# A change to a kernel

A Trainium2 kernel in Tile. Each change is traced through the code before it is run; then its result is given, and at the end why.

## The inputs

From the reference program:

~~~python
D_MODEL = 1024
BATCH = 1
SEQ = 1024
DEPTH = 2
HEAD_DIM = 64
D_MIX = D_MODEL
N_Q_HEADS = 8
N_KV_HEADS = 2
GQA_GROUP = N_Q_HEADS // N_KV_HEADS
ATTN_W = N_Q_HEADS * HEAD_DIM
KV_W = N_KV_HEADS * HEAD_DIM
N_SG_HEADS = 4
SG_W = N_SG_HEADS * HEAD_DIM
SG_CHUNK = 128
N_CONV_GROUPS = 4
CONV_W = N_CONV_GROUPS * HEAD_DIM
CONV_K = 3
D_FF = 2816
Q_BLOCK = 128
GRID_W = 64
ROPE_THETA = 10000.0
AXIS_DIM = HEAD_DIM // 2
EPS = 1e-6
PROJ_SPLITS = (ATTN_W, KV_W, KV_W, SG_W, SG_W, CONV_W, CONV_W, CONV_W)
PROJ_W = sum(PROJ_SPLITS)
kernel_name = "hybrid_parallel_heads_encoder"
_drawn_inputs = setup_inputs
def setup_inputs(seed: int = 0) -> dict:
    key = jax.random.key(seed)
    ks = jax.random.split(key, 16)
    f32 = jnp.float32
    nrm = lambda k, shape, s: jax.random.normal(k, shape, f32) * s
    res_scale = (2.0 * DEPTH) ** -0.5
    return {
        "x": jax.random.normal(ks[0], (BATCH, SEQ, D_MODEL), f32),
        "norm1_g": 1.0 + nrm(ks[1], (DEPTH, D_MODEL), 0.02),
        "w_in": nrm(ks[2], (DEPTH, D_MODEL, PROJ_W), D_MODEL ** -0.5),
        "q_norm_g": 1.0 + nrm(ks[3], (DEPTH, HEAD_DIM), 0.02),
        "k_norm_g": 1.0 + nrm(ks[4], (DEPTH, HEAD_DIM), 0.02),
        "sg_norm_g": 1.0 + nrm(ks[5], (DEPTH, SG_W), 0.02),
        "sg_w": nrm(ks[6], (DEPTH, N_SG_HEADS, SG_CHUNK, SG_CHUNK), 0.5 * SG_CHUNK ** -0.5),
        "sg_b": 1.0 + nrm(ks[7], (DEPTH, N_SG_HEADS, SG_CHUNK), 0.1),
        "conv_w": nrm(ks[8], (DEPTH, CONV_K, CONV_W), CONV_K ** -0.5),
        "w_out": nrm(ks[9], (DEPTH, D_MIX, D_MODEL), D_MIX ** -0.5 * res_scale),
        "norm2_g": 1.0 + nrm(ks[10], (DEPTH, D_MODEL), 0.02),
        "ffn_w_up": nrm(ks[11], (DEPTH, D_MODEL, 2 * D_FF), D_MODEL ** -0.5),
        "ffn_conv_w": nrm(ks[12], (DEPTH, CONV_K, 2 * D_FF), CONV_K ** -0.5),
        "ffn_w_down": nrm(ks[13], (DEPTH, D_FF, D_MODEL), D_FF ** -0.5 * res_scale),
    }
def setup_inputs(seed=0):
    import zlib
    import numpy as np
    out = dict(_drawn_inputs(seed))
    spreads = {}
    factors = {'norm1_g': 3.778,
     'q_norm_g': 32.478,
     'k_norm_g': 34.12,
     'sg_norm_g': 40.319,
     'norm2_g': 18.286,
     'sg_b': 4.008}
    for name, (base, spread) in spreads.items():
        noise = np.random.default_rng([zlib.crc32(name.encode()), seed]).standard_normal(out[name].shape)
        drawn = base * np.exp(spread * noise) if base else spread * noise
        out[name] = __import__('jax').numpy.asarray(drawn.astype(out[name].dtype))
    for name, factor in factors.items():
        out[name] = (out[name] * factor).astype(out[name].dtype)
    return out
~~~

## The kernel

This version passes the check below.

~~~python
from contextlib import ExitStack
import concourse.bass as bass
import concourse.tile as tile
from concourse import mybir
from concourse._compat import with_exitstack
from concourse.masks import make_identity
F32 = mybir.dt.float32
F32R = mybir.dt.float32r
AF = mybir.ActivationFunctionType
ALU = mybir.AluOpType
AX = mybir.AxisListType
P = 128
D = 1024
NT = 1024
NB = NT // P
KC = D // P
DFF = 2816
NFF = DFF // P
EPS = 1e-6
C_K, C_SU, C_CB, C_CC, C_CX = 512, 768, 1280, 1536, 1792
FILL = (4.0, 1.5, 3.0)
TAIL = 1
LAG = 2
SLOTS = (0, 1, 3, 4)
QSLOT = 5
CHUNKS = (2, 3, 3, 3)
DW = (("E3", "E4", "E8", "W3"), ("H4", "E3", "E4"), ("H2", "E8", "W3"), ("H4", "E3", "E4"))
DA = ("E0", "E1", "E2", "E5")
DRING = (
    "W1", "W4", "Z0", "Z1", "G0", "G2", "G3", "W2", "E6", "E7", "E9", "G6", "G7", "W0",
    "W5", "G4", "G1", "G5",
)
D_LO = "vpvp"
D_T = "p"
D_SUM = "vvvv"
D_FIN = "vvvvvvvv"
UPRING = ("E5", "E0", "E1", "E2", "E6", "E7", "E9", "G6", "G7")
GK = "W0"
assert 2 * sum(CHUNKS) == NFF
WO_RAW = ("E5", "G1", "G0", "W1")
WO_H = "aaaa"
WO_L = "vpvp"
PRE = 16.0
CW0 = ("E8", "E1", "W0")
KVLEAD = 1
SGB = 3
QT0 = KVLEAD + 7
CWE = ("p", "p")
class Trunk:
    def __init__(self, ctx, tc, ins, out):
        self.tc, self.nc, self.out = tc, tc.nc, out
        self.i = ins
        nc = self.nc
        self.sb = ctx.enter_context(tc.tile_pool(name="sb", bufs=1))
        self.sm = ctx.enter_context(tc.tile_pool(name="sm", bufs=1))
        self.ps = ctx.enter_context(
            tc.tile_pool(name="ps", bufs=2, space=bass.MemoryType.PSUM)
        )
        self.n = 0
        self.ident = self.sm.tile([P, P], F32, tag="ident", name="ident")
        make_identity(nc, self.ident)
        self.identr = self.sm.tile([P, P], F32R, tag="identr", name="identr")
        nc.vector.tensor_copy(self.identr, self.ident)
        self.mhalf = self.sm.tile([P, 8], F32, tag="mhalf", name="mhalf")
        nc.gpsimd.memset(self.mhalf, -0.5)
        self.accn = 0
        self.splitn = 0
    def name(self, s):
        self.n += 1
        return f"{s}_{self.n}"
    def slot(self, tag, shape, dt=F32):
        return self.sb.tile([P] + list(shape), dt, tag=tag, name=self.name(tag))
    def S(self, tag, shape=(1024,), dt=F32):
        return self.slot(tag, shape, dt)
    def small(self, tag, shape, dt=F32, bufs=2):
        return self.sm.tile(list(shape), dt, tag=tag, bufs=bufs, name=self.name(tag))
    def big(self, dt=F32):
        return self.ps.tile([P, 1024], dt, tag="big", bufs=2, name=self.name("big"))
    def acc(self, kind=None, dt=F32):
        if kind is None:
            kind = ("pa", "po", "pa", "pf")[self.accn % 4]
            self.accn += 1
        return self.ps.tile(
            [P, 512], dt, tag=kind, bufs=2 if kind == "pa" else 1, name=self.name(kind)
        )
    def copy(self, eng, out, in_):
        nc = self.nc
        if eng == "a":
            nc.scalar.activation(out, in_, AF.Copy)
        elif eng == "v":
            nc.vector.tensor_copy(out, in_)
        else:
            nc.gpsimd.tensor_scalar(
                out=out, in0=in_, scalar1=1.0, scalar2=1.0, op0=ALU.mult, op1=ALU.mult
            )
    def split(self, h, l, src, eh, el):
        self.copy(eh, h, src)
        e = self.nc.vector if el == "v" else self.nc.gpsimd
        e.tensor_tensor(out=l, in0=src, in1=h.bitcast(F32), op=ALU.subtract)
    def rstd(self, ss, n, width=1, tag=""):
        ms = self.small("ms" + tag, [P, width], bufs=2)
        self.nc.gpsimd.tensor_scalar(
            out=ms, in0=ss, scalar1=1.0 / n, scalar2=EPS, op0=ALU.mult, op1=ALU.add
        )
        r = self.small("rs" + tag, [P, width], bufs=3)
        self.nc.gpsimd.tensor_tensor(out=r, in0=ms, in1=self.mhalf[:, 0:width], op=ALU.pow)
        return r
    def mm3(self, out, lh, ll, rh, rl, start, stop):
        mm = self.nc.tensor.matmul
        mm(out, lh, rh, start=start, stop=False)
        mm(out, lh, rl, start=False, stop=False)
        mm(out, ll, rh, start=False, stop=stop)
    def wpiece(self, src, raw, h, l, eh="p", el="p"):
        sh = list(src.shape[1:])
        w = self.S(raw, sh)
        self.nc.sync.dma_start(w, src)
        th, tl = self.S(h, sh, F32R), self.S(l, sh, F32R)
        self.split(th, tl, w, eh, el)
        return th, tl
    def consts(self, L):
        nc, i = self.nc, self.i
        raw = self.S("W4", [2, P])
        nc.gpsimd.memset(raw, 0.0)
        fw = i["ffn_conv_w"][L]
        for k in range(2):
            nc.sync.dma_start(
                raw[44 * k : 44 * k + 44, 0, :], fw[k].rearrange("(m c) -> m c", c=P)
            )
        nc.sync.dma_start(raw[0:44, 1, :], fw[2].rearrange("(m c) -> m c", c=P))
        nc.sync.dma_start(
            raw[88:94, 0, :], i["conv_w"][L].rearrange("k (j c) -> (k j) c", c=P)
        )
        nc.sync.dma_start(raw[94:98, 0, :], i["sg_b"][L])
        pt = self.acc()
        for j in range(2):
            nc.tensor.transpose(pt[:, j * P : (j + 1) * P], raw[:, j, :], self.ident)
        cst = self.small("cst", [P, 172], bufs=1)
        nc.vector.tensor_copy(cst, pt[:, 0:172])
        self.cst = cst
        half = self.small("csth", [P, 3, 22], bufs=1)
        for k, o in enumerate((22, 66, 150)):
            nc.vector.tensor_scalar_mul(half[:, k, :], cst[:, o : o + 22], 0.5)
        self.csth = half
        gs = self.small("gs", [P, 384], bufs=1)
        nc.sync.dma_start(gs[:, 0:64], i["q_norm_g"][L].partition_broadcast(P))
        nc.sync.dma_start(gs[:, 64:128], i["k_norm_g"][L].partition_broadcast(P))
        nc.sync.dma_start(gs[:, 128:384], i["sg_norm_g"][L].partition_broadcast(P))
        self.gs = gs
    def fcw(self, m, k):
        if m >= NFF:
            return self.csth[:, k, m - NFF : m - NFF + 1]
        o = (0, 44, 128)[k] + m
        return self.cst[:, o : o + 1]
    def ropetabs(self):
        nc = self.nc
        cs = self.S("W4", [2, 8, 64])
        nc.sync.dma_start(cs[:, 0], self.i["cos_tab"].rearrange("(b p) c -> p b c", p=P))
        nc.sync.dma_start(cs[:, 1], self.i["sin_tab"].rearrange("(b p) c -> p b c", p=P))
        res = []
        for n, tag in ((0, "Z0"), (1, "Z1")):
            g = self.gs[:, n * 64 : n * 64 + 64]
            if n == 0:
                g2 = self.small("gq", [P, 64], bufs=1)
                nc.vector.tensor_scalar_mul(g2, g, 0.125)
                g = g2
            t = self.slot(tag, [2, 8, 64])
            nc.vector.tensor_tensor(
                out=t[:, 0], in0=cs[:, 0], in1=g.unsqueeze(1).to_broadcast([P, 8, 64]),
                op=ALU.mult,
            )
            gv = g.rearrange("p (x s f) -> p x s f", x=2, s=2)
            tv = t[:, 1].rearrange("p b (x s f) -> p b x s f", x=2, s=2)
            sv = cs[:, 1].rearrange("p b (x s f) -> p b x s f", x=2, s=2)
            for x in range(2):
                for s in range(2):
                    nc.vector.tensor_tensor(
                        out=tv[:, :, x, s, :],
                        in0=sv[:, :, x, s, :],
                        in1=gv[:, x, 1 - s, :].unsqueeze(1).to_broadcast([P, 8, 16]),
                        op=ALU.mult,
                    )
            res.append(t)
        self.qtab, self.ktab = res
    def load_g(self, g, tag):
        t = self.slot(tag, [D])
        self.nc.sync.dma_start(t, g.partition_broadcast(P))
        return t
    def alloc_hT(self):
        tags = [p[hl] for hl in range(2) for p in self.hreg]
        return [self.slot(t, [KC, 512], F32R) for t in tags]
    def norm_a(self, b, xt, g, tags):
        nc = self.nc
        xs = self.S(tags[b % 2])
        ss = self.small("ss", [P, 1], bufs=4)
        nc.scalar.activation(xs, xt, AF.Square, accum_out=ss)
        r = self.rstd(ss, D, tag="x")
        nc.vector.scalar_tensor_tensor(
            out=xs, in0=xt, scalar=r, in1=g, op0=ALU.mult, op1=ALU.mult
        )
        return xs
    def norm_b(self, b, xs, hT):
        nc = self.nc
        pt = self.big()
        for k in range(KC):
            nc.tensor.transpose(
                pt[:, k * P : (k + 1) * P], xs[:, k * P : (k + 1) * P], self.ident
            )
        h, l = hT[b // 4], hT[2 + b // 4]
        s = slice((b % 4) * P, (b % 4 + 1) * P)
        pv = pt.rearrange("p (k t) -> p k t", k=KC)
        self.nc.scalar.activation(h[:, :, s], pv, AF.Copy)
        nc.vector.tensor_tensor(
            out=l[:, :, s], in0=pv, in1=h[:, :, s].bitcast(F32), op=ALU.subtract
        )
    def hblk(self, hT, b, k):
        s = slice((b % 4) * P, (b % 4 + 1) * P)
        return hT[b // 4][:, k, s], hT[2 + b // 4][:, k, s]
    def tok_mm(self, acc, hT, b, W, kper):
        for k in range(KC):
            lh, ll = self.hblk(hT, b, k)
            wh, wl = W[k // kper]
            self.mm3(acc, lh, ll, wh[:, k % kper, :], wl[:, k % kper, :], k == 0, k == KC - 1)
    def chan_mm_steps(self, acc, hT, half, W):
        wh, wl = W
        mm = self.nc.tensor.matmul
        for k in range(KC):
            h, l = hT[half][:, k, :], hT[2 + half][:, k, :]
            for j, (a, b) in enumerate(((wh, h), (wh, l), (wl, h))):
                mm(acc, a[:, k, :], b, start=k + j == 0, stop=k == KC - 1 and j == 2)
                if k < KC - 1 or j < 2:
                    yield
    def chan_mm(self, acc, hT, half, W):
        wh, wl = W
        for k in range(KC):
            self.mm3(
                acc, wh[:, k, :], wl[:, k, :], hT[half][:, k, :], hT[2 + half][:, k, :],
                k == 0, k == KC - 1,
            )
    def w_cols(self, L, c0, n):
        return self.i["w_in"][L][:, c0 : c0 + n].rearrange("(k p) c -> p k c", p=P)
    def load_wsv(self, L, js=range(4)):
        v = self.w_cols(L, C_SU, 512)
        raws = ("E8", "E9", "G6", "W0") if L == 0 else ("E8", "E9", "E8", "E9")
        for j in js:
            self.wsv[j] = self.wpiece(
                v[:, 2 * j : 2 * j + 2, :], raws[j], f"E{j}", f"E{4 + j}",
                *(("a", "v") if L == 0 and j % 2 == 0 else ("p", "p")),
            )
    def susv(self, L, b, hT):
        nc = self.nc
        if b % 4 == 0:
            self.su[b // 4] = self.S(f"G{b // 4}", [4, 256])
            self.vnh[b // 4] = self.S(f"G{2 + b // 4}", [4, 256], F32R)
            self.vnl[b // 4] = self.S(f"G{4 + b // 4}", [4, 256], F32R)
        acc = self.acc()
        self.tok_mm(acc, hT, b, self.wsv, 2)
        nc.scalar.activation(self.su[b // 4][:, b % 4, :], acc[:, 0:256], AF.Copy)
        vn = self.S("W5", [256])
        ss = self.small("ssv", [P, 1], bufs=2)
        nc.scalar.activation(vn, acc[:, 256:512], AF.Square, accum_out=ss)
        r = self.rstd(ss, 256, tag="v")
        nc.vector.scalar_tensor_tensor(
            out=vn, in0=acc[:, 256:512], scalar=r, in1=self.gs[:, 128:384],
            op0=ALU.mult, op1=ALU.mult,
        )
        self.split(self.vnh[b // 4][:, b % 4, :], self.vnl[b // 4][:, b % 4, :], vn, "p", "p")
    def load_sgw(self, L):
        nc = self.nc
        ws = self.S("W4", [4, P])
        nc.sync.dma_start(ws, self.i["sg_w"][L].rearrange("h p q -> p h q"))
        pt = self.acc()
        for h in range(4):
            nc.tensor.transpose(pt[:, h * P : (h + 1) * P], ws[:, h, :], self.ident)
        t = self.S("W2", [2, 4, P], F32R)
        pv = pt.rearrange("p (h q) -> p h q", h=4)
        nc.scalar.activation(t[:, 0], pv, AF.Copy)
        nc.vector.tensor_tensor(out=t[:, 1], in0=pv, in1=t[:, 0].bitcast(F32), op=ALU.subtract)
        self.wst = t
    def sg_half(self, half):
        nc = self.nc
        for h in range(4):
            acc = self.acc()
            av = acc[:, 0:256].rearrange("p (n c) -> p n c", c=64)
            cs = slice(h * 64, h * 64 + 64)
            self.mm3(
                av, self.wst[:, 0, h, :], self.wst[:, 1, h, :],
                self.vnh[half][:, :, cs], self.vnl[half][:, :, cs], True, True,
            )
            u = self.su[half][:, :, cs]
            nc.vector.scalar_tensor_tensor(
                out=u, in0=av, scalar=self.cst[:, 94 + h : 95 + h], in1=u,
                op0=ALU.add, op1=ALU.mult,
            )
        B = self.S(("E2", "W2")[half], [2, 512])
        for kc in range(2):
            acc = self.acc()
            for n in range(4):
                nc.tensor.transpose(
                    acc[:, n * P : (n + 1) * P],
                    self.su[half][:, n, kc * P : (kc + 1) * P], self.ident,
                )
            nc.scalar.activation(B[:, kc, :], acc, AF.Copy)
        self.mB[half] = B
    def conv3(self, t, u, w):
        nc = self.nc
        nc.scalar.activation(t, u, AF.Copy, scale=w[1])
        nc.vector.scalar_tensor_tensor(
            out=t[:, 1:NT], in0=u[:, 0 : NT - 1], scalar=w[0], in1=t[:, 1:NT],
            op0=ALU.mult, op1=ALU.add,
        )
        nc.vector.scalar_tensor_tensor(
            out=t[:, 0 : NT - 1], in0=u[:, 1:NT], scalar=w[2], in1=t[:, 0 : NT - 1],
            op0=ALU.mult, op1=ALU.add,
        )
    def cw_load(self, L, c0, n):
        return self.wpiece(
            self.w_cols(L, c0, P), "E5" if n else CW0[0], ("G6", "G7")[n % 2] if n else CW0[1],
            ("W0", "W3")[n % 2] if n else CW0[2], *(CWE if n == 0 else ("p", "p")),
        )
    def conv_steps(self, L, hT):
        nc = self.nc
        order = [(j, c) for j in range(2) for c in (C_CC, C_CX, C_CB)]
        self.mC = [None, None]
        W = {0: self.cw_load(L, order[0][1], 0)}
        for n, (j, c) in enumerate(order):
            if n + 1 < len(order):
                j2, c2 = order[n + 1]
                W[n + 1] = self.cw_load(L, c2 + j2 * P, n + 1)
            if c == C_CC:
                cc = self.S("G1")
            elif c == C_CX:
                t = self.mC[j] = self.S(("Z0", "Z1")[j])
            for half in range(2):
                s = slice(half * 512, half * 512 + 512)
                pm = self.acc("pf")
                yield from self.chan_mm_steps(pm, hT, half, W[n])
                if c == C_CC:
                    nc.scalar.activation(cc[:, s], pm, AF.Copy)
                elif c == C_CX:
                    nc.vector.tensor_tensor(out=cc[:, s], in0=pm, in1=cc[:, s], op=ALU.mult)
                    if half == 1:
                        w = [self.cst[:, 88 + 2 * k + j : 89 + 2 * k + j] for k in range(3)]
                        self.conv3(t, cc, w)
                else:
                    nc.vector.tensor_tensor(out=t[:, s], in0=pm, in1=t[:, s], op=ALU.mult)
                yield
    def load_kvw(self, L):
        v = self.w_cols(L, C_K, 256)
        self.kvw = [
            self.wpiece(v[:, 4 * j : 4 * j + 4, :], ("E8", "E9")[j], ("G6", "G7")[j],
                        ("W0", "W3")[j], "a", "v")
            for j in range(2)
        ]
    def load_qw(self, L):
        v = self.w_cols(L, 0, 512)
        h, l = (self.slot(t, [KC, 512], F32R) for t in self.xreg)
        for j in range(4):
            raw = self.S(("E8", "E9")[j % 2], [2, 512])
            self.nc.sync.dma_start(raw, v[:, 2 * j : 2 * j + 2, :])
            s = slice(2 * j, 2 * j + 2)
            self.split(h[:, s], l[:, s], raw, "pa"[j % 2], "pv"[j % 2])
        self.qw = [(h, l)]
    def rope(self, dst, acc, nh, tab, b, tmp):
        nc = self.nc
        w = nh * 64
        a3 = acc[:, 0:w].rearrange("p (h c) -> p h c", c=64)
        t1 = tmp[:, 0, 0:w].rearrange("p (h c) -> p h c", c=64)
        t2 = tmp[:, 1, 0:w].rearrange("p (h c) -> p h c", c=64)
        nc.scalar.activation(t2, a3, AF.Square)
        ss = self.small("ssq", [P, 8], bufs=2)
        nc.vector.tensor_reduce(out=ss[:, 0:nh], in_=t2, op=ALU.add, axis=AX.X)
        r = self.rstd(ss[:, 0:nh], 64, nh)
        C = tab[:, 0, b, :].unsqueeze(1).to_broadcast([P, nh, 64])
        nc.vector.tensor_tensor(out=t1, in0=a3, in1=C, op=ALU.mult)
        a5 = acc[:, 0:w].rearrange("p (g s f) -> p g s f", s=2, f=16)
        t5 = tmp[:, 1, 0:w].rearrange("p (g s f) -> p g s f", s=2, f=16)
        S = tab[:, 1, b, :].rearrange("p (x s f) -> p x s f", s=2, f=16)
        for s in range(2):
            for x in range(2):
                nc.vector.tensor_tensor(
                    out=t5[:, x::2, s, :], in0=a5[:, x::2, 1 - s, :],
                    in1=S[:, x, s, :].unsqueeze(1).to_broadcast([P, nh, 16]), op=ALU.mult,
                )
        nc.vector.tensor_tensor(out=t1, in0=t1, in1=t2, op=ALU.add)
        nc.gpsimd.tensor_tensor(
            out=dst.rearrange("p (h c) -> p h c", c=64), in0=t1,
            in1=r.unsqueeze(2).to_broadcast([P, nh, 64]), op=ALU.mult,
        )
    def kv_block(self, b, hT):
        nc = self.nc
        if b % 4 == 0:
            for g in range(2):
                self.kT[g][b // 4] = self.S(("E9", "W1", "W4", "W5")[2 * g + b // 4], [2, 512], F32R)
            self.V[b // 4] = self.S(("E3", "E4")[b // 4], [4, 2, 2, 64], F32R)
        acc = self.acc("pa")
        self.tok_mm(acc[:, 0:256], hT, b, self.kvw, 4)
        av = acc[:, 128:256].rearrange("p (g c) -> p g c", c=64)
        V = self.V[b // 4]
        nc.scalar.activation(V[:, b % 4, :, 0, :], av, AF.Copy)
        nc.vector.tensor_tensor(
            out=V[:, b % 4, :, 1, :], in0=av, in1=V[:, b % 4, :, 0, :].bitcast(F32),
            op=ALU.subtract,
        )
        kr = self.small("kr", [P, 128], bufs=2)
        if b == 0:
            self.ktmp = self.S("E5", [4, 2, 128])
        tmp = self.ktmp[:, b % 4]
        self.rope(kr, acc, 2, self.ktab, b, tmp)
        if b == 0:
            self.kcat = self.S("E0", [2, 2, 2, 2, 64], F32R)
        kc = self.kcat[:, b % 2]
        k3 = kr.rearrange("p (g c) -> p g c", c=64)
        kb = k3.unsqueeze(2).to_broadcast([P, 2, 2, 64])
        self.split(kc[:, :, 0], kc[:, :, 1], kb, "a", "v")
        pt = self.acc(("po", "pf")[b % 2], dt=F32R)
        kf = kc.rearrange("p g l d c -> p (g l) (d c)")
        for j in range(4):
            nc.tensor.transpose(pt[:, j * P : (j + 1) * P], kf[:, j, :], self.identr)
        for g in range(2):
            nc.scalar.activation(
                self.kT[g][b // 4][:, :, (b % 4) * P : (b % 4 + 1) * P],
                pt[:, g * 256 : g * 256 + 256].rearrange("p (l t) -> p l t", l=2), AF.Copy,
            )
    def q_block(self, b, hT):
        if b % 2 == 0:
            self.q[b // 2] = self.S(f"G{2 + b // 2}", [2, 512])
        acc = self.big()[:, 0:512]
        self.tok_mm(acc, hT, b, self.qw, 8)
        tmp = self.S(f"E{6 + b % 2}", [2, 512])
        self.rope(self.q[b // 2][:, b % 2, :], acc, 8, self.qtab, b, tmp)
    def q_transpose(self, b):
        nc = self.nc
        q = self.q[b // 2][:, b % 2, :]
        pt = self.big()[:, 0:512]
        for j in range(4):
            nc.tensor.transpose(
                pt[:, j * P : (j + 1) * P], q[:, j * P : (j + 1) * P], self.ident
            )
        pv = pt.rearrange("p (j t) -> p j t", j=4)
        qT = self.S("G0", [4, 2, P], F32R)
        for e in range(2):
            src = pv[64 * e : 64 * e + 64]
            h = qT[0:64, :, e, :]
            nc.scalar.activation(h, src, AF.Copy)
            nc.vector.tensor_tensor(
                out=qT[64:128, :, e, :], in0=src, in1=h.bitcast(F32), op=ALU.subtract
            )
        self.qT = qT.rearrange("p j e t -> p (j e) t")
    def ring(self):
        self.phn += 1
        return f"E{6 + self.phn % 3}"
    def att_scores(self, u, r, pu):
        nc = self.nc
        g = u % 2
        S = self.big()
        for half in range(2):
            o = S[:, half * 512 : half * 512 + 512]
            q = self.qT[:, 4 * g + r, :]
            nc.tensor.matmul(o, q, self.kT[g][half][:, 0, :], start=True, stop=False)
            nc.tensor.matmul(o, q, self.kT[g][half][:, 1, :], start=False, stop=True)
        nm = self.small("nm", [P, 1], bufs=4)
        nc.vector.tensor_reduce(out=nm, in_=S, op=ALU.max, axis=AX.X, negate=True)
        sm = self.small("sm", [P, 1], bufs=4)
        p = pu[:, r, :]
        nc.scalar.activation(p, S, AF.Exp, bias=nm, accum_out=sm)
        rv = self.small("rv", [P, 1], bufs=4)
        nc.vector.reciprocal(rv, sm)
        nc.gpsimd.tensor_scalar(
            out=p, in0=p, scalar1=rv, scalar2=1.0, op0=ALU.mult, op1=ALU.mult
        )
    def att_T(self, kc, pu):
        nc = self.nc
        pt = self.acc("pa")
        for r in range(4):
            nc.tensor.transpose(
                pt[:, r * P : (r + 1) * P], pu[:, r, kc * P : (kc + 1) * P], self.ident
            )
        hl = self.S(self.ring(), [2, 512], F32R)
        nc.scalar.activation(hl[:, 0, :], pt, AF.Copy)
        nc.vector.tensor_tensor(
            out=hl[:, 1, :], in0=pt, in1=hl[:, 0, :].bitcast(F32), op=ALU.subtract
        )
        return hl
    def att_PV(self, u, kc, O, hl):
        v = self.V[kc // 4][:, kc % 4, u % 2].rearrange("p l c -> p (l c)")
        self.nc.tensor.matmul(O, v, hl[:, 0, :], start=kc == 0, stop=False)
        self.nc.tensor.matmul(O, v, hl[:, 1, :], start=False, stop=kc == 7)
    def att_out(self, u, O):
        nc = self.nc
        b, g = u // 2, u % 2
        th = b // 4
        if b % 4 == 0:
            self.mA[th][g] = self.S((("E0", "E1"), ("G2", "G3"))[th][g], [2, 512])
        Ov = O.rearrange("p (j e t) -> p j e t", j=2, e=2)
        tmp = self.small("ot", [P, 2, P], bufs=2)
        s = slice((b % 4) * P, (b % 4 + 1) * P)
        A = self.mA[th][g]
        nc.scalar.activation(tmp[0:64], Ov[64:128, :, 0, :], AF.Copy)
        nc.scalar.activation(tmp[64:128], Ov[0:64, :, 1, :], AF.Copy)
        nc.vector.tensor_tensor(out=A[0:64, :, s], in0=Ov[0:64, :, 0, :], in1=tmp[0:64], op=ALU.add)
        nc.vector.tensor_tensor(
            out=A[64:128, :, s], in0=Ov[64:128, :, 1, :], in1=tmp[64:128], op=ALU.add
        )
    def attention(self, filler):
        NU = 2 * NB
        due = PRE
        prev = None
        left = []
        for u in range(NU + 2):
            if u < NU:
                pu = self.slot(self.xreg[u % 2], [4, 1024])
            O, hls = None, []
            for kc in range(8):
                if u == 0:
                    while due >= 1:
                        next(filler, None)
                        due -= 1
                if 0 < u <= NU:
                    hls.append(self.att_T(kc, prev))
                if u < NU and kc in SLOTS:
                    self.att_scores(u, SLOTS.index(kc), pu)
                if u % 2 == 1 and u < NU - 1 and kc == QSLOT:
                    self.q_transpose(u // 2 + 1)
                if u <= NU:
                    due += FILL[0] if u == 0 else FILL[2] if u == NU else FILL[1]
                while due >= 1:
                    next(filler, None)
                    due -= 1
                if left:
                    self.att_PV(*left.pop(0))
                    if not left:
                        self.att_out(u - 2, O0)
                if 0 < u <= NU and kc >= LAG:
                    O = O or self.acc("po")
                    self.att_PV(u - 1, kc - LAG, O, hls[kc - LAG])
            if 0 < u <= NU:
                for kc in range(8 - LAG, 8 - TAIL):
                    self.att_PV(u - 1, kc, O, hls[kc])
                left = [(u - 1, kc, O, hls[kc]) for kc in range(8 - TAIL, 8)]
                O0 = O
                if not left:
                    self.att_out(u - 1, O)
            prev = pu
    def load_wo0(self, L):
        v = self.i["w_out"][L][:, 0:512].rearrange("(k p) c -> p k c", p=P)
        T = [self.slot(t, [2, 4, 512], F32R) for t in self.xreg]
        raws = []
        for j in range(4):
            raw = self.S(WO_RAW[j], [2, 512])
            k = (4, 6, 0, 2)[j]
            self.nc.sync.dma_start(raw, v[:, k : k + 2, :])
            raws.append(raw)
        for j in range(4):
            t, s = T[j // 2], slice(2 * (j % 2), 2 * (j % 2) + 2)
            self.split(t[:, 0, s, :], t[:, 1, s, :], raws[j], WO_H[j], WO_L[j])
        self.wo0 = [(t[:, 0], t[:, 1]) for t in (T[1], T[0])]
    def load_wo1(self, L):
        v = self.i["w_out"][L][:, 512:1024].rearrange("(k p) c -> p k c", p=P)
        raws = []
        for j in range(4):
            raw = self.S(("E5", "E8", "E3", "E4")[j], [2, 512])
            self.nc.sync.dma_start(raw, v[:, 2 * j : 2 * j + 2, :])
            raws.append(raw)
        self.wo1 = []
        for j in range(4):
            th = self.S(("E9", "W1", "W4", "W5")[j], [2, 512], F32R)
            tl = self.S(("G4", "G0", "E6", "E7")[j], [2, 512], F32R)
            self.split(th, tl, raws[j], "pa"[j % 2], "pv"[j % 2])
            self.wo1.append((th, tl))
    def out_proj(self, b, half):
        nc = self.nc
        th = b // 4
        s = slice((b % 4) * P, (b % 4 + 1) * P)
        t = slice(b * P, (b + 1) * P)
        n = b % 2
        mh = self.S(("G6", "G7")[n], [8, P], F32R)
        ml = self.S(("W0", "W3")[n], [8, P], F32R)
        srcs = [
            (slice(4, 6), self.mB[th][:, :, s]), (6, self.mC[0][:, t]), (7, self.mC[1][:, t]),
            (slice(0, 2), self.mA[th][0][:, :, s]), (slice(2, 4), self.mA[th][1][:, :, s]),
        ]
        for k, src in srcs:
            self.split(mh[:, k, :], ml[:, k, :], src, "a", "p")
        acc = self.acc()
        W, kper = (self.wo0, 4) if half == 0 else (self.wo1, 2)
        for n, k in enumerate([4, 5, 6, 7, 0, 1, 2, 3]):
            wh, wl = W[k // kper]
            self.mm3(
                acc, mh[:, k, :], ml[:, k, :], wh[:, k % kper, :], wl[:, k % kper, :], n == 0, n == 7
            )
        xv = self.x[b][:, half * 512 : half * 512 + 512]
        nc.vector.tensor_tensor(out=xv, in0=acc, in1=xv, op=ALU.add)
    def norm2_alloc(self):
        self.raw = [self.slot(t, [KC, 512]) for t in self.hreg[0]]
        self.A = {n: self.slot(t, [2, 4, 512], F32R) for n, t in zip(("11", "12"), self.xreg)}
    def norm2_b(self, b, xs):
        nc = self.nc
        pt = self.big()
        for k in range(KC):
            nc.tensor.transpose(
                pt[:, k * P : (k + 1) * P], xs[:, k * P : (k + 1) * P], self.ident
            )
        pv = pt.rearrange("p (k t) -> p k t", k=KC)
        s = slice((b % 4) * P, (b % 4 + 1) * P)
        nc.scalar.activation(self.raw[b // 4][:, :, s], pv, AF.Copy)
        if b == 4:
            self.A["22"] = self.slot(self.xo[0], [2, 4, 512], F32R)
        for n, k in (("11", 0), ("12", 4)) if b < 4 else (("22", 4),):
            h, l = self.A[n][:, 0, :, s], self.A[n][:, 1, :, s]
            self.split(h, l, pv[:, k : k + 4, :], "a", "v")
    def norm2_s(self, b):
        nc = self.nc
        s = slice((b % 4) * P, (b % 4 + 1) * P)
        a11, a12 = self.raw[0][:, 0:4, s], self.raw[0][:, 4:8, s]
        a21, a22 = self.raw[1][:, 0:4, s], self.raw[1][:, 4:8, s]
        tt = nc.vector.tensor_tensor
        tt(out=a22, in0=a21, in1=a22, op=ALU.add)
        tt(out=a21, in0=a11, in1=a21, op=ALU.subtract)
        tt(out=a11, in0=a22, in1=a11, op=ALU.subtract)
        tt(out=a12, in0=a12, in1=a11, op=ALU.subtract)
    def norm2_end(self):
        r0, r1 = self.raw
        for n, src, where, els in (
            ("S3", r1[:, 0:4], ("G0", "G2", "G3", "W2"), "vp"),
            ("S1", r1[:, 4:8], self.xo[1], "vp"),
            ("S2", r0[:, 0:4], ("W1", "W4", "Z0", "Z1"), "vv"),
            ("S4", r0[:, 4:8], ("W5", "G4", "G1", "G5"), "vp"),
        ):
            if isinstance(where, str):
                t = self.A[n] = self.slot(where, [2, 4, 512], F32R)
                for k in (0, 2):
                    self.split(t[:, 0, k : k + 2], t[:, 1, k : k + 2], src[:, k : k + 2], "a", els[k // 2])
            else:
                t = self.A[n] = [self.S(w, [2, 512], F32R) for w in where]
                for k in range(2):
                    self.split(t[k], t[2 + k], src[:, 2 * k : 2 * k + 2], "a", els[k])
    def a_op(self, n, k):
        t = self.A[n]
        if isinstance(t, list):
            return t[k // 2][:, k % 2, :], t[2 + k // 2][:, k % 2, :]
        return t[:, 0, k, :], t[:, 1, k, :]
    def up_prep(self, L, f):
        nc = self.nc
        raws = []
        for j, m in enumerate((f, NFF + f)):
            v = self.i["ffn_w_up"][L][:, m * P : (m + 1) * P].rearrange("(k p) c -> p k c", p=P)
            w = self.S(("E3", "E4", "E8", "W3")[(2 * f + j) % 4], [KC, P])
            nc.sync.dma_start(w, v)
            raws += [w[:, 0:4], w[:, 4:8]]
        b11, b21, b12, b22 = raws
        B = {}
        def split(n, src, el="p"):
            t = self.S(UPRING[self.wun % len(UPRING)], [2, 4, P], F32R)
            self.wun += 1
            self.split(t[:, 0], t[:, 1], src, "a", el)
            B[n] = t
        def sub(out, a, b):
            nc.gpsimd.tensor_tensor(out=out, in0=a, in1=b, op=ALU.subtract)
        split("11", b11, "v")
        sub(b11, b12, b11)
        split("T1", b11)
        sub(b11, b22, b11)
        split("T2", b11, "v")
        split("21", b21)
        sub(b12, b22, b12)
        split("T3", b12, "v")
        split("22", b22)
        sub(b21, b21, b11)
        split("T4", b21)
        return B
    def block_mm(self, out, a, B, first, last):
        mm = self.nc.tensor.matmul
        for k in range(4):
            h, l = self.a_op(a, k)
            wh, wl = B[:, 0, k, :], B[:, 1, k, :]
            for j, (w, x) in enumerate(((wh, h), (wh, l), (wl, h))):
                mm(
                    out, w, x, start=first and k + j == 0, stop=k == 3 and j == 2,
                    skip_group_check=True,
                )
    def up_tile(self, f, B):
        nc = self.nc
        tmp = self.slot(self.hreg[0][1 - f % 2], [4, 1024])
        ug, uv, tg, tv = (tmp[:, n, :] for n in range(4))
        lo, hi = slice(0, 512), slice(512, 1024)
        p1, u1, p5 = tg[:, lo], tv[:, lo], tv[:, hi]
        add = lambda out, ps, sb: nc.vector.tensor_tensor(out=out, in0=ps, in1=sb, op=ALU.add)
        cp = lambda out, ps: nc.scalar.activation(out, ps, AF.Copy)
        u, c2, c5 = (self.acc(t) for t in ("pa", "po", "pf"))
        self.block_mm(u, "11", B["11"], True, False)
        cp(p1, u)
        self.block_mm(c5, "S1", B["T1"], True, False)
        cp(p5, c5)
        self.block_mm(u, "S2", B["T2"], False, False)
        cp(u1, u)
        self.block_mm(c2, "12", B["21"], True, True)
        add(ug[:, lo], c2, p1)
        self.block_mm(u, "S3", B["T3"], False, False)
        add(uv[:, hi], u, p5)
        self.block_mm(c5, "S4", B["22"], False, True)
        add(uv[:, lo], c5, u1)
        self.block_mm(u, "22", B["T4"], False, True)
        cp(ug[:, hi], u)
        cv, cg = self.big(), self.big()
        self.conv3(cv, uv, [self.fcw(NFF + f, k) for k in range(3)])
        self.conv3(cg, ug, [self.fcw(f, k) for k in range(3)])
        nc.scalar.activation(ug, cg, AF.Tanh, scale=0.5)
        nc.vector.scalar_tensor_tensor(
            out=tg, in0=ug, scalar=1.0, in1=cg, op0=ALU.add, op1=ALU.mult
        )
        if f % 2 == 0:
            self.gk = self.S(GK)
            nc.vector.tensor_tensor(out=self.gk, in0=cv, in1=tg, op=ALU.mult)
            nc.sync.dma_start(self.gdram[f // 2][:, 0, :], self.gk[:, lo])
            return
        nc.vector.tensor_tensor(out=tv, in0=cv, in1=tg, op=ALU.mult)
        a11, a21, a12, a22 = self.gk[:, lo], self.gk[:, hi], tv[:, lo], tv[:, hi]
        s3, s2, s1, s4 = (tmp[:, n // 2, (n % 2) * 512 : (n % 2) * 512 + 512] for n in range(4))
        for e, o, p, q, op in (
            (0, s3, a11, a21, ALU.subtract), (1, s1, a21, a22, ALU.add),
            (2, s2, s1, a11, ALU.subtract), (3, s4, a12, s2, ALU.subtract),
        ):
            self.vp(D_SUM[e]).tensor_tensor(out=o, in0=p, in1=q, op=op)
        nc.sync.dma_start(self.gdram[f // 2][:, 5:7, :], tv.rearrange("p (a c) -> p a c", a=2))
        nc.sync.dma_start(
            self.gdram[f // 2][:, 1:5, :], tmp[:, 0:2, :].rearrange("p n (a c) -> p (n a) c", a=2)
        )
    def vp(self, e):
        return self.nc.vector if e == "v" else self.nc.gpsimd
    def down_w(self, L, c, i0):
        W = []
        for tag in DW[c]:
            if tag[0] == "H":
                t = self.slot(tag, [4, D])
                W += [t[:, n, :] for n in range(4)]
            else:
                W.append(self.S(tag))
        for n, w in enumerate(W):
            f = 2 * i0 + n
            self.nc.sync.dma_start(w, self.i["ffn_w_down"][L][f * P : (f + 1) * P, :])
        lo, hi = slice(0, 512), slice(512, 1024)
        return [(W[2 * n][:, lo], W[2 * n][:, hi], W[2 * n + 1][:, lo], W[2 * n + 1][:, hi])
                for n in range(len(W) // 2)]
    def down_split(self, src):
        t = self.S(DRING[self.drn % len(DRING)], [2, 512], F32R)
        self.drn += 1
        self.split(t[:, 0], t[:, 1], src, "a", D_LO[self.drn % len(D_LO)])
        return t
    def down_ops(self, c, i0, W, m, G):
        sub = lambda o, p, q: self.vp(D_T).tensor_tensor(out=o, in0=p, in1=q, op=ALU.subtract)
        ops = []
        for n, (b11, b12, b21, b22) in enumerate(W):
            if m % 2 == 0:
                w = min(2, 7 - m)
                G[n] = self.S(DA[self.dan % len(DA)], [2, 512])
                self.dan += 1
                self.nc.sync.dma_start(G[n][:, 0:w], self.gdram[i0 + n][:, m : m + w, :])
            if m == 1:
                sub(b11, b12, b11)
                sub(b12, b22, b12)
            elif m == 2:
                sub(b12, b22, b11)
            elif m == 6:
                sub(b21, b21, b12)
            a = self.down_split(G[n][:, m % 2])
            ops.append((a, self.down_split((b11, b12, b12, b11, b22, b21, b21)[m])))
        return ops
    def down_chunk(self, L, c, i0, W, store):
        nc = self.nc
        first, last = c == 0, c + 1 == len(CHUNKS)
        x0, x1 = self.xt
        lo, hi = slice(0, 512), slice(512, 1024)
        dst = [self.Y[0], self.Y[1], self.Y[2], self.Y[3], x0[:, :, hi], x0[:, :, lo], x1[:, :, lo]]
        G = {}
        for m in range(7):
            ops = self.down_ops(c, i0, W, m, G)
            for h in range(2):
                kind = self.dpn % 4
                self.dpn += 1
                if kind % 2 == 0:
                    t = self.big()
                    banks = [t[:, lo], t[:, hi]]
                else:
                    banks = [self.acc(k) for k in (("pa", "pa"), ("po", "pf"))[kind // 2]]
                for j, o in enumerate(banks):
                    s = slice((2 * h + j) * P, (2 * h + j + 1) * P)
                    for n, (a, b) in enumerate(ops):
                        self.mm3(o, a[:, 0, s], a[:, 1, s], b[:, 0], b[:, 1], n == 0, n == len(ops) - 1)
                if kind % 2 == 0:
                    parts = [(t.rearrange("p (j c) -> p j c", j=2), dst[m][:, 2 * h : 2 * h + 2])]
                else:
                    parts = [(banks[j], dst[m][:, 2 * h + j]) for j in range(2)]
                for src, d in parts:
                    if first and m < 4:
                        nc.scalar.activation(d, src, AF.Copy)
                    else:
                        nc.vector.tensor_tensor(out=d, in0=src, in1=d, op=ALU.add)
                if last:
                    s = slice(2 * h, 2 * h + 2)
                    y1, y4, y3, y5 = (y[:, s] for y in self.Y)
                    x11, x12, x21, x22 = x0[:, s, lo], x0[:, s, hi], x1[:, s, lo], x1[:, s, hi]
                    todo = {
                        0: [(x11, y1, 0)],
                        2: [(y3, y1, 1), (x12, y3, 2), (y4, y3, 3), (x21, y4, 4), (x22, y4, 5)],
                        3: [(x12, y5, 6), (x22, y5, 7)],
                    }
                    for d, y, e in todo.get(m, ()):
                        self.vp(D_FIN[e]).tensor_tensor(out=d, in0=d, in1=y, op=ALU.add)
                    if store is not None and m >= 5:
                        for b in (2 * h, 2 * h + 1):
                            b += 4 * (m - 5)
                            nc.sync.dma_start(store[b], self.x[b])
    def alloc_x(self, tags):
        t = [self.slot(tag, [4, D]) for tag in tags]
        self.xt = t
        self.x = [t[b // 4][:, b % 4, :] for b in range(NB)]
    def load_x(self, b, src):
        self.nc.sync.dma_start(self.x[b], src[b])
    def run(self, depth):
        nc, i = self.nc, self.i
        xin = i["x"][0].rearrange("(b p) d -> b p d", p=P)
        xout = self.out[0].rearrange("(b p) d -> b p d", p=P)
        gdram = self.tc.dram_tile([NFF // 2, P, 7, 512], F32, name="gdram")
        self.gdram = [gdram[n] for n in range(NFF // 2)]
        self.xreg, self.hreg = ("H0", "H1"), [("H2", "H3"), ("H4", "H5")]
        for L in range(depth):
            if L == 0:
                self.alloc_x(self.xreg)
            hT = self.alloc_hT()
            self.su, self.vnh, self.vnl = [0, 0], [0, 0], [0, 0]
            self.mB, self.mA = [0, 0], [[0, 0], [0, 0]]
            self.kT, self.V, self.q = [[0, 0], [0, 0]], [0, 0], [0] * 4
            self.phn = self.wun = 0
            self.wsv = [None] * 4
            if L > 0:
                g1 = self.load_g(i["norm1_g"][L], "W1")
                self.load_wsv(L)
                self.consts(L)
            xs = [None] * NB
            for b in range(NB + 2):
                if b < NB:
                    if L == 0:
                        self.load_x(b, xin)
                        if b == 0:
                            g1 = self.load_g(i["norm1_g"][L], "W1")
                            self.load_wsv(L, (0, 1))
                        elif b == 1:
                            self.load_wsv(L, (2, 3))
                            self.consts(L)
                    xs[b] = self.norm_a(b, self.x[b], g1, ("Z0", "Z1"))
                if 0 <= b - 1 < NB:
                    self.norm_b(b - 1, xs[b - 1], hT)
                if 0 <= b - 2 < NB:
                    self.susv(L, b - 2, hT)
            self.load_kvw(L)
            self.load_sgw(L)
            self.load_qw(L)
            self.ropetabs()
            if L > 0:
                for b in range(NB):
                    nc.sync.dma_start(xout[b], self.x[b])
            self.sg_half(0)
            for n in range(NB + KVLEAD):
                if n < NB:
                    self.kv_block(n, hT)
                if n == SGB:
                    self.sg_half(1)
                if n >= KVLEAD:
                    self.q_block(n - KVLEAD, hT)
                if n == QT0:
                    self.q_transpose(0)
            filler = self.conv_steps(L, hT)
            with self.tc.manual_schedule(engines={mybir.EngineType.PE}):
                self.attention(filler)
                for _ in filler:
                    pass
            self.load_wo0(L)
            self.xo = self.hreg[1]
            self.alloc_x(self.xo)
            for b in range(NB):
                self.load_x(b, xin if L == 0 else xout)
            self.load_wo1(L)
            for b in range(NB):
                self.out_proj(b, 0)
            g2 = self.load_g(i["norm2_g"][L], "E8")
            self.norm2_alloc()
            B = {}
            for b in range(NB + 2):
                if b < NB:
                    self.out_proj(b, 1)
                    nc.sync.dma_start(xout[b], self.x[b])
                if 0 <= b - 1 < NB:
                    xs[b - 1] = self.norm_a(b - 1, self.x[b - 1], g2, ("G1", "G5"))
                if 0 <= b - 2 < NB:
                    self.norm2_b(b - 2, xs[b - 2])
                    if b - 2 >= 4:
                        self.norm2_s(b - 2)
            self.norm2_end()
            B[0] = self.up_prep(L, 0)
            for f in range(NFF):
                if f + 1 < NFF:
                    B[f + 1] = self.up_prep(L, f + 1)
                self.up_tile(f, B.pop(f))
            self.alloc_x(self.xreg)
            for b in range(NB):
                self.load_x(b, xout)
            self.drn = self.dan = self.dpn = 0
            i0, nxt = 0, self.down_w(L, 0, 0)
            ya, yb = (self.slot(t, [2, 4, 512]) for t in ("H3", "H5"))
            self.Y = [ya[:, 0], ya[:, 1], yb[:, 0], yb[:, 1]]
            for c, size in enumerate(CHUNKS):
                W, i1 = nxt, i0 + size
                if c + 1 < len(CHUNKS):
                    nxt = self.down_w(L, c + 1, i1)
                self.down_chunk(L, c, i0, W, xout if L == depth - 1 else None)
                i0 = i1
@with_exitstack
def trunk(ctx: ExitStack, tc: tile.TileContext, ins, out, depth):
    Trunk(ctx, tc, ins, out).run(depth)
_INS = [
    "x", "norm1_g", "w_in", "q_norm_g", "k_norm_g", "sg_norm_g", "sg_w", "sg_b", "conv_w",
    "w_out", "norm2_g", "ffn_w_up", "ffn_conv_w", "ffn_w_down",
]
_OUTS = [((1, 1024, 1024), "float32")]
def _rope_tables():
    import numpy as np
    f = np.float32
    inv = (f(1.0) / np.power(f(10000.0), np.arange(16, dtype=f) * f(2) / f(32))).astype(f)
    t = np.arange(NT)
    cos, sin = [], []
    for pos in (t // 64, t % 64):
        a = (pos.astype(f)[:, None] * inv[None, :]).astype(np.float64)
        c, s = np.cos(a).astype(f), np.sin(a).astype(f)
        cos += [c, c]
        sin += [-s, s]
    return np.concatenate(cos, 1), np.concatenate(sin, 1)
def kernel(**inputs):
    import numpy as _np
    import concourse.bacc as _bacc
    import concourse.tile as _tile
    from concourse import mybir as _mybir
    from concourse.bass_utils import run_bass_kernel_spmd as _run
    nc = _bacc.Bacc("TRN2", target_bir_lowering=False, num_devices=1)
    arrays, aps = {}, {}
    data = {n: _np.ascontiguousarray(inputs[n]) for n in _INS}
    data["cos_tab"], data["sin_tab"] = _rope_tables()
    for name, a in data.items():
        arrays[f"in_{name}_dram"] = a
        aps[name] = nc.dram_tensor(
            f"in_{name}_dram", a.shape, _mybir.dt.from_np(a.dtype), kind="ExternalInput"
        ).ap()
    out = nc.dram_tensor(
        "out_0_dram", _OUTS[0][0], _mybir.dt.from_np(_np.dtype(_OUTS[0][1])), kind="ExternalOutput"
    ).ap()
    with _tile.TileContext(nc, schedule_with_timeline_sim=True) as tc:
        trunk(tc, aps, out, inputs["w_in"].shape[0])
    r = _run(nc, [arrays], core_ids=[0])
    return r.results[0]["out_0_dram"]
~~~

## The check

Each version is built for the chip and then run in the instruction-level simulator with its race detector on. The run must end, and the outputs must be finite and agree with the reference within bounds. A version can fail by a data race, a semaphore race, a deadlock, NaN or inf, wrong values, a read of memory that it has not written, or a refusal by the build. The simulator fills memory that was never written with NaN and refuses most reads of bytes that still belong to an earlier tile. Tile gives a tile its slot at its first write; tiles of one tag take their slots in the order in which the code first writes them, while other ready work may be reordered; a deadlock over slots is found when the kernel is built.

## Change 1, to the kernel above

~~~diff
--- before.py
+++ after.py
@@ -34,7 +34,7 @@
 D_T = "p"
 D_SUM = "vvvv"
 D_FIN = "vvvvvvvv"
-UPRING = ("E5", "E0", "E1", "E2", "E6", "E7", "E9", "G6", "G7")
+UPRING = ("E0", "E1", "E2", "E5", "E6", "E7", "E9", "G6", "G7")
 GK = "W0"
 assert 2 * sum(CHUNKS) == NFF
 WO_RAW = ("E5", "G1", "G0", "W1")
@@ -621,9 +621,9 @@
     def norm2_end(self):
         r0, r1 = self.raw
         for n, src, where, els in (
-            ("S3", r1[:, 0:4], ("G0", "G2", "G3", "W2"), "vp"),
             ("S1", r1[:, 4:8], self.xo[1], "vp"),
             ("S2", r0[:, 0:4], ("W1", "W4", "Z0", "Z1"), "vv"),
+            ("S3", r1[:, 0:4], ("G0", "G2", "G3", "W2"), "vp"),
             ("S4", r0[:, 4:8], ("W5", "G4", "G1", "G5"), "vp"),
         ):
             if isinstance(where, str):
@@ -639,35 +639,36 @@
         if isinstance(t, list):
             return t[k // 2][:, k % 2, :], t[2 + k // 2][:, k % 2, :]
         return t[:, 0, k, :], t[:, 1, k, :]
-    def up_prep(self, L, f):
-        nc = self.nc
+    def up_load(self, L, f):
         raws = []
         for j, m in enumerate((f, NFF + f)):
             v = self.i["ffn_w_up"][L][:, m * P : (m + 1) * P].rearrange("(k p) c -> p k c", p=P)
             w = self.S(("E3", "E4", "E8", "W3")[(2 * f + j) % 4], [KC, P])
-            nc.sync.dma_start(w, v)
+            self.nc.sync.dma_start(w, v)
             raws += [w[:, 0:4], w[:, 4:8]]
+        return raws
+    def up_split(self, src, el="p"):
+        t = self.S(UPRING[self.wun % len(UPRING)], [2, 4, P], F32R)
+        self.wun += 1
+        self.split(t[:, 0], t[:, 1], src, "a", el)
+        return t
+    def up_prep(self, f, raws, B):
         b11, b21, b12, b22 = raws
-        B = {}
-        def split(n, src, el="p"):
-            t = self.S(UPRING[self.wun % len(UPRING)], [2, 4, P], F32R)
-            self.wun += 1
-            self.split(t[:, 0], t[:, 1], src, "a", el)
-            B[n] = t
         def sub(out, a, b):
-            nc.gpsimd.tensor_tensor(out=out, in0=a, in1=b, op=ALU.subtract)
-        split("11", b11, "v")
+            self.nc.gpsimd.tensor_tensor(out=out, in0=a, in1=b, op=ALU.subtract)
+        if not B:
+            B["11"] = self.up_split(b11, "v")
         sub(b11, b12, b11)
-        split("T1", b11)
+        B["T1"] = self.up_split(b11)
         sub(b11, b22, b11)
-        split("T2", b11, "v")
-        split("21", b21)
+        B["T2"] = self.up_split(b11, "v")
+        if "21" not in B:
+            B["21"] = self.up_split(b21)
         sub(b12, b22, b12)
-        split("T3", b12, "v")
-        split("22", b22)
+        B["T3"] = self.up_split(b12, "v")
+        B["22"] = self.up_split(b22)
         sub(b21, b21, b11)
-        split("T4", b21)
-        return B
+        B["T4"] = self.up_split(b21)
     def block_mm(self, out, a, B, first, last):
         mm = self.nc.tensor.matmul
         for k in range(4):
@@ -678,22 +679,39 @@
                     out, w, x, start=first and k + j == 0, stop=k == 3 and j == 2,
                     skip_group_check=True,
                 )
-    def up_tile(self, f, B):
-        nc = self.nc
-        tmp = self.slot(self.hreg[0][1 - f % 2], [4, 1024])
+    def up_ahead(self, f, raws):
+        B = {"11": self.up_split(raws[0], "v"), "21": self.up_split(raws[1], "v")}
+        u, c2 = self.acc("pa"), self.acc(("po", "pf")[f])
+        self.block_mm(u, "11", B["11"], True, False)
+        self.block_mm(c2, "12", B["21"], True, True)
+        if f == 0:
+            self.gk = self.S(GK)
+        p1 = self.gk[:, f * 512 : f * 512 + 512]
+        self.nc.scalar.activation(p1, u, AF.Copy)
+        return B, u, c2, p1
+    def up_tile(self, f, B, ahead=None):
+        nc = self.nc
+        if f < 2:
+            self.tmp[f] = self.slot(self.hreg[0][1 - f], [4, 1024])
+        tmp = self.tmp[f % 2]
         ug, uv, tg, tv = (tmp[:, n, :] for n in range(4))
         lo, hi = slice(0, 512), slice(512, 1024)
-        p1, u1, p5 = tg[:, lo], tv[:, lo], tv[:, hi]
+        p1, p5, u1 = tg[:, lo], tg[:, hi], tv[:, lo]
         add = lambda out, ps, sb: nc.vector.tensor_tensor(out=out, in0=ps, in1=sb, op=ALU.add)
         cp = lambda out, ps: nc.scalar.activation(out, ps, AF.Copy)
-        u, c2, c5 = (self.acc(t) for t in ("pa", "po", "pf"))
-        self.block_mm(u, "11", B["11"], True, False)
-        cp(p1, u)
+        if ahead:
+            u, c2, p1 = ahead
+            c5 = self.big()[:, lo] if f == 0 else self.acc("po")
+        else:
+            u, c2, c5 = (self.acc(t) for t in ("pa", "po", "pf"))
+            self.block_mm(u, "11", B["11"], True, False)
+            cp(p1, u)
         self.block_mm(c5, "S1", B["T1"], True, False)
         cp(p5, c5)
         self.block_mm(u, "S2", B["T2"], False, False)
         cp(u1, u)
-        self.block_mm(c2, "12", B["21"], True, True)
+        if not ahead:
+            self.block_mm(c2, "12", B["21"], True, True)
         add(ug[:, lo], c2, p1)
         self.block_mm(u, "S3", B["T3"], False, False)
         add(uv[:, hi], u, p5)
@@ -882,9 +900,9 @@
             self.load_wo1(L)
             for b in range(NB):
                 self.out_proj(b, 0)
-            g2 = self.load_g(i["norm2_g"][L], "E8")
+            g2 = self.load_g(i["norm2_g"][L], "E5")
             self.norm2_alloc()
-            B = {}
+            ahead, raws, self.tmp = [], {}, [None, None]
             for b in range(NB + 2):
                 if b < NB:
                     self.out_proj(b, 1)
@@ -895,12 +913,19 @@
                     self.norm2_b(b - 2, xs[b - 2])
                     if b - 2 >= 4:
                         self.norm2_s(b - 2)
+                if b - 2 in (4, 6):
+                    f = len(ahead)
+                    raws[f] = self.up_load(L, f)
+                    ahead.append(self.up_ahead(f, raws[f]))
             self.norm2_end()
-            B[0] = self.up_prep(L, 0)
+            B = {0: ahead[0][0], 1: ahead[1][0]}
+            self.up_prep(0, raws[0], B[0])
             for f in range(NFF):
                 if f + 1 < NFF:
-                    B[f + 1] = self.up_prep(L, f + 1)
-                self.up_tile(f, B.pop(f))
+                    if f + 1 >= 2:
+                        raws[f + 1], B[f + 1] = self.up_load(L, f + 1), {}
+                    self.up_prep(f + 1, raws.pop(f + 1), B[f + 1])
+                self.up_tile(f, B.pop(f), ahead[f][1:] if f < 2 else None)
             self.alloc_x(self.xreg)
             for b in range(NB):
                 self.load_x(b, xout)
~~~

### Trace

**Step 1. The diff, hunk by hunk.**
- `UPRING`: E5 moves from index 0 to index 3.
- `norm2_end`: S3 is built after S1 and S2; its tags are unchanged.
- `up_prep` is broken into `up_load` (tags E3, E4, E8, W3), `up_split` (ring slots) and `up_prep`, which skips "11" and "21" where `B` already holds them.
- `up_ahead` is new. It takes two ring slots, a "pa" accumulator, a "po" (f=0) or "pf" (f=1) accumulator, and half of a W0 tile for p1.
- `up_tile`: `tmp` is allocated for f=0,1 only; p5 and u1 move; c5 is a half of "big" for f=0 and "po" for f=1.
- `run`: g2 moves from E8 to E5; `up_ahead` runs at b=6 and b=8; raws and B are passed on.

**Step 2. Ring order.** Over the first two tiles `wun` gives 0:E0 "11"(0), 1:E1 "21"(0), 2:E2 "11"(1), 3:E5 "21"(1), 4:E6 T1(0), 5:E7 T2(0), 6:E9 T3(0), 7:G6 "22"(0), 8:G7 T4(0), 9:E0 T1(1), up to 13:E6 T4(1). At b=6, E0 and E1 last held `mA[0]`, read by `out_proj` for b<4 only. At b=8, E2 (`mB[0]`) is finished, and E5 holds g2, whose last reader is `norm_a(7)` earlier in that same iteration. None of these four slots, taken at b=6 and b=8, needs a later product.

**Step 3. Reordering of `norm2_end`.** S1 goes to H5, the home of x[4..7]. Its release needs `norm_a(7)` and the store of x[7], both earlier in the code. S3's tags are disjoint from S1's and S2's. The reorder is harmless.

**Step 4. Raw loads.** For f=0, (2f+j)%4 gives E3 and E4, whose wo1 raws have already been split. For f=1 it gives E8 and W3. W3 was `ml` of `out_proj` at odd b, last at b=7, and b=8 makes no `out_proj` call. E8 is free because g2 has left it. "11" and "21" are split before `sub(b11, b12, b11)` overwrites b11, and b21 is overwritten only at the end. Values agree.

**Step 5. Operands of the early products.** `block_mm(u, "11", ...)` and `block_mm(c2, "12", ...)` read `A["11"]` and `A["12"]`, written by `norm2_b(b)` for b<4. At b=6, `norm2_b(4)` has been traced, so all four blocks are there. `raw` is not read.

**Step 6. Is W0 free at b=6, and does p1 of f=1 survive?** `out_proj(6,1)` uses W0 and comes first in iteration 6; `out_proj(7,1)` uses W3. So the early gk tile can take W0. Its second half holds p1(1), while `up_tile(0)` makes a new `self.gk = self.S(GK)` before `up_tile(1)` reads p1(1). The new tile's first write must wait for the release of the old one, hence for `add(ug[:, lo], c2, p1)` of tile 1. That add needs c2(1), p1(1) and the slot H2, none of which comes from the new gk. The wait therefore points forward in the code without forming a cycle, provided other ready work may overtake, which Tile allows.

**Step 7. PSUM accumulators across iterations 6 to 8.** `up_ahead(0)` executes `u, c2 = self.acc("pa"), self.acc(("po", "pf")[f])`. So "po", which has `bufs=1`, is first written by c2(0) at b=6. Nothing in `up_ahead` evacuates c2: only u is copied, into p1. The only reader of c2(0) is `add(ug[:, lo], c2, p1)` in `up_tile(0)`.

Does anything traced in between ask for "po"? Iteration 7 begins with `self.out_proj(b, 1)`, whose `acc = self.acc()` takes its kind from `("pa", "po", "pa", "pf")[self.accn % 4]`.

**Step 8. The value of `accn` at `out_proj(7,1)`, layer 0.** Calls with no kind:
- `consts`: 1
- `susv`: 8
- `load_sgw`: 1
- `sg_half`: 4 + 2 each, twice, 12
- `out_proj(b,0)`: 8
- `out_proj(0..6, 1)`: 7

The rest name their kind (`kv_block`, `att_T`, attention's O, conv, `up_ahead`) or use `big()` (`norm_b`, `q_block`, `q_transpose`, `att_scores`, `norm2_b`), so they do not count. The sum is 37, and 37 % 4 = 1, which is "po". As a cross-check, `out_proj(6,1)` has 36, kind "pa", and precedes `up_ahead(0)`.

So `out_proj(7,1)` asks for the single "po" slot straight after c2(0) took it. Tiles of one tag are first written in code order, so c2(0) goes first and `out_proj(7,1)` must wait for its release.

**Step 9. Can c2(0) be released without `out_proj(7,1)`?** The releasing add writes `ug[:, lo]` in `tmp[0] = self.slot(self.hreg[0][1 - f], [4, 1024])`, tag H3. H3 holds `self.raw[1]`. That tile is written by `norm2_b(4..7)` and read by `norm2_s` and by the S3 and S1 splits of `norm2_end`, so its release needs all of these. `norm2_b(7)` transposes xs[7], which `norm_a(7, self.x[7])` makes, and x[7]'s upper half is written by `out_proj(7,1)`:

`tensor_tensor(out=xv, in0=acc, in1=xv)`.

The cycle is therefore: matmuls of `out_proj(7,1)` → "po" slot → release of c2(0) → add of `up_tile(0)` → slot H3 → release of raw[1] → `norm2_b(7)` → `norm_a(7)` → x[7] → `out_proj(7,1)`.

Reordering cannot break it, because every link is a data dependency or a slot held by the tag's order. The PSUM page of the Trainium skill gives eight banks per partition. Two "big" tiles of two banks, two "pa", one "po" and one "pf" use all eight, so no spare bank stands behind "po".

**Step 10. The remaining places.** In layer 1 the count starts at 38, so `out_proj(7,1)` has 75, kind "pf", while c2(0) holds "po". That layer would not jam there, but layer 0 comes first. After `up_ahead(1)` both "pa" tiles, "po" and "pf" are held, and only `big()` is used until `up_tile(0)` frees "po" for c5 of tile 1. c5 of tile 0 in `big` is released by `add(uv[:, lo], c5, u1)`, which leaves cg its slot. The p5 and u1 halves of tg and tv are disjoint and read before the conv results overwrite them.

**Step 11. Weighing.** The data flow, ring, SBUF tags and early gk tile hold up. The one fault is the layer 0 cycle over the "po" slot, and it exists on every schedule. It concerns slot allocation, so the build should meet it before any value is computed. The forecast is a deadlock.

Verdict before the run: it deadlocks (chance of passing: 4 in 100).

### Result

The version deadlocked.

~~~text
DeadlockException: Deadlock detected!
Tile E3_1013_5132 (needed by I-5133, InstDMACopy from kernel.py::647) is waiting for a slot of tag 'E3' of pool 'sb' (bufs=1); all of that tag's slots are held by E3_958_4806.
Tile E8_1026_5246 (needed by I-5247, InstDMACopy from kernel.py::647) is waiting for a slot of tag 'E8' of pool 'sb' (bufs=1); all of that tag's slots are held by E8_978_4931.
Tile E4_1014_5134 (needed by I-5135, InstDMACopy from kernel.py::647) is waiting for a slot of tag 'E4' of pool 'sb' (bufs=1); all of that tag's slots are held by E4_959_4808.
Tile E5_981_4938 (needed by I-4939, InstActivation from kernel.py::89) is waiting for a slot of tag 'E5' of pool 'sb' (bufs=1); all of that tag's slots are held by E5_902_4406.
Tile H0_1307_7977 (needed by I-7979, InstDMACopy from kernel.py::836) is waiting for a slot of tag 'H0' of pool 'sb' (bufs=1); all of that tag's slots are held by H0_905_4410.
Tile E6_998_5014 (needed by I-5015, InstActivation from kernel.py::89) is waiting for a slot of tag 'E6' of pool 'sb' (bufs=1); all of that tag's slots are held by E6_875_4095.
Tile E9_1000_5022 (needed by I-5023, InstActivation from kernel.py::89) is waiting for a slot of tag 'E9' of pool 'sb' (bufs=1); all of that tag's slots are held by E9_870_4086.
Tile H1_1308_7978 (needed by I-7983, InstDMACopy from kernel.py::836) is waiting for a slot of tag 'H1' of pool 'sb' (bufs=1); all of that tag's slots are held by H1_906_4411.
Tile W3_979_4933 (needed by I-4934, InstDMACopy from kernel.py::647) is waiting for a slot of tag 'W3' of pool 'sb' (bufs=1); all of that tag's slots are held by W3_966_4845.
Tile H4_1315_7997 (needed by I-8000, InstDMACopy from kernel.py::758) is waiting for a slot of tag 'H4' of pool 'sb' (bufs=1); all of that tag's slots are held by H4_957_4799.
Tile po_967_4856 (needed by I-4857, InstMatmult from kernel.py::110) is waiting for a slot of tag 'po' of pool 'ps' (bufs=1); all of that tag's slots are held by po_963_4817.
[cut]
~~~

## Trying a fix

Steps 7 to 9 found this. `po_967_4856` is the accumulator of `out_proj(7,1)`; its holder `po_963_4817` is `c2(0)` from `up_ahead(0)`. The E5, E8 and W3 waits follow from it. The message is cut. That one call needs a kind not held for long.

~~~diff
--- before.py
+++ after.py
@@ -582,5 +582,5 @@
         for k, src in srcs:
             self.split(mh[:, k, :], ml[:, k, :], src, "a", "p")
-        acc = self.acc()
+        acc = self.acc("pa" if (b, half) == (NB - 1, 1) else None)
         W, kper = (self.wo0, 4) if half == 0 else (self.wo1, 2)
         for n, k in enumerate([4, 5, 6, 7, 0, 1, 2, 3]):
~~~

At `out_proj(7,1)` u(0) holds one of two "pa" slots, so the other serves it and is released by its own add before u(1). The call no longer advances `accn`, so layer 1 starts at 37, but no other unnamed accumulator falls between the early products and their readers. PSUM stays at eight banks. The remaining risk is the early `gk` tile, whose last read stands after the next `gk` write in the code; that wait has no cycle. Chance of passing: 88 in 100.

The patched version passed the check.

The run confirms that naming "pa" for `out_proj(7,1)` removes the deadlock, which the count places in layer 0; the patched version was not run on a chip. It cures the fault and keeps both early calls at b=6 and b=8. "a kind not held for long" is inexact: u(0) holds one "pa" slot even longer than c2(0) holds "po", and the second slot serves. The call gives up its place in the rotation. No other place needs mending.

## Why change 1 failed

The rule that decides the case comes from the stated check: tiles of one tag are first written in the order of the code, so with one slot the later tile waits until the earlier one is released. Reordering of other ready work cannot help when that release depends on the later tile's own product.

Before the change, c2 was taken in `up_tile`, after the last `out_proj`, so no rotating accumulator could fall between its first write and its reader.

On a chip. The build stops while the instructions are being ordered, so no program exists and nothing reaches a chip.

The trace in hindsight. Step 1 has one false detail: it says that p5 and u1 move, but u1 is `tv[:, lo]` both before and after, and only p5 moves, from `tv[:, hi]` to `tg[:, hi]`. It does not touch the verdict. Steps 7 to 9 decided it, and they hold.

Recounting gives the same figures: 36 ("pa") for `out_proj(6, 1)`, 37 for `out_proj(7, 1)`, and 75 ("pf") in layer 1. The ring indices 0 to 13 also hold.

Step 6 found no cycle through the early gk tile in W0. The failing run could not settle it, but the patched version keeps that tile unchanged and passed. Step 10's claim that layer 1 would not jam with its count starting at 38 was not run: in the patched version that count starts at 37, and `out_proj(7, 1)` names "pa" there too.

To carry over. When a change moves an accumulator's first write ahead of existing work but leaves its reader late, count which tag each intervening rotating allocation takes. Then check whether the held tile's release depends, through data or through another tile's slot (here the destination's), on work that now waits for that tag.
